# A change to a kernel

A Trainium2 kernel in raw Bass. Each change is traced through the code before it is run; then its result is given, and at the end why.

## The inputs

From the reference program:

~~~python
D_MODEL = 1024
BATCH = 1
SEQ = 512
DEPTH = 2
DEC_BATCH = 8
DEC_SEQ = 16
PAST_LEN = 256
CHUNK = 64
HEAD_DIM = 64
N_MLSTM_HEADS = 4
N_ATT_HEADS = 8
N_POOL_GROUPS = 4
POOL_GROUP_DIM = 64
POOL_WINDOWS = (2, 4, 8, 16)
POOL_HIST = 15
D_MLSTM = N_MLSTM_HEADS * HEAD_DIM
D_ATT = N_ATT_HEADS * HEAD_DIM
D_POOL = N_POOL_GROUPS * POOL_GROUP_DIM
D_MIX = D_MLSTM + D_ATT + D_POOL
N_IDX_HEADS = 4
D_IDX = 64
TOPK_MAX = 256
IDX_QBLK = 32
N_BUCKETS = 32
MAX_DISTANCE = 128
D_FF = 2816
N_EXPERTS = 8
TOP_K = 2
D_FF_EXPERT = 1408
N_DENSE = (DEPTH + 1) // 2
N_MOE = DEPTH // 2
D_IN = 4 * D_MLSTM + 2 * N_MLSTM_HEADS + 3 * D_ATT + N_IDX_HEADS * D_IDX + D_IDX + N_IDX_HEADS + D_POOL
FORGET_BIAS = 3.0
EPS = 1e-6
kernel_name = 'hybrid_streaming_mlstm_dsa_pool_step'
_drawn_inputs = setup_inputs
def setup_inputs(seed: int = 0) -> dict:
    key = jax.random.key(seed)
    keys = list(jax.random.split(key, 40))
    counter = [0]
    def nrm(shape, scale=1.0):
        k = keys[counter[0]]
        counter[0] += 1
        return jax.random.normal(k, shape, jnp.float32) * scale
    D = D_MODEL
    inputs = {
        'x_prompt': nrm((BATCH, SEQ, D)),
        'x_sample': nrm((DEC_BATCH, DEC_SEQ, D)),
        'c_prompt': nrm((BATCH, D)),
        'c_sample': nrm((DEC_BATCH, D)),
        'cache_k': nrm((DEPTH, DEC_BATCH, PAST_LEN, N_ATT_HEADS, HEAD_DIM)),
        'cache_v': nrm((DEPTH, DEC_BATCH, PAST_LEN, N_ATT_HEADS, HEAD_DIM)),
        'cache_kidx': nrm((DEPTH, DEC_BATCH, PAST_LEN, D_IDX)),
        'state_C': nrm((DEPTH, DEC_BATCH, N_MLSTM_HEADS, HEAD_DIM, HEAD_DIM), 0.5),
        'state_n': nrm((DEPTH, DEC_BATCH, N_MLSTM_HEADS, HEAD_DIM)),
        'state_m': nrm((DEPTH, DEC_BATCH, N_MLSTM_HEADS)),
        'state_pool': nrm((DEPTH, DEC_BATCH, POOL_HIST, D_POOL)),
        'rel_bias': nrm((N_BUCKETS, N_ATT_HEADS), 0.5),
        'norm_g': 1.0 + nrm((DEPTH, 2, D), 0.02),
        'w_ada': nrm((DEPTH, D, 6 * D), 0.5 * D ** -0.5),
        'b_ada': nrm((DEPTH, 6 * D), 0.02),
        'w_in': nrm((DEPTH, D, D_IN), D ** -0.5),
        'b_gates': jnp.concatenate([nrm((DEPTH, N_MLSTM_HEADS), 0.1),
                                    FORGET_BIAS + nrm((DEPTH, N_MLSTM_HEADS), 0.1)], axis=-1),
        'w_pool': nrm((DEPTH, N_POOL_GROUPS, POOL_GROUP_DIM, POOL_GROUP_DIM), POOL_GROUP_DIM ** -0.5),
        'pool_scale': 1.0 + nrm((DEPTH, D_POOL), 0.02),
        'w_out': nrm((DEPTH, D_MIX, D), D_MIX ** -0.5),
        'w1': nrm((N_DENSE, D, D_FF), D ** -0.5),
        'w3': nrm((N_DENSE, D, D_FF), D ** -0.5),
        'w2': nrm((N_DENSE, D_FF, D), D_FF ** -0.5),
        'w_router': nrm((N_MOE, D, N_EXPERTS), D ** -0.5),
        'b_router': nrm((N_MOE, N_EXPERTS), 0.01),
        'we1': nrm((N_MOE, N_EXPERTS, D, D_FF_EXPERT), D ** -0.5),
        'we3': nrm((N_MOE, N_EXPERTS, D, D_FF_EXPERT), D ** -0.5),
        'we2': nrm((N_MOE, N_EXPERTS, D_FF_EXPERT, D), D_FF_EXPERT ** -0.5),
        'final_g': 1.0 + nrm((D,), 0.02),
    }
    return inputs
def setup_inputs(seed=0):
    import zlib
    import numpy as np
    out = dict(_drawn_inputs(seed))
    spreads = {}
    factors = {'pool_scale': 4.941, 'b_router': 5.067, 'final_g': 2.933}
    for name, (base, spread) in spreads.items():
        noise = np.random.default_rng([zlib.crc32(name.encode()), seed]).standard_normal(out[name].shape)
        drawn = base * np.exp(spread * noise) if base else spread * noise
        out[name] = __import__('jax').numpy.asarray(drawn.astype(out[name].dtype))
    for name, factor in factors.items():
        out[name] = (out[name] * factor).astype(out[name].dtype)
    return out
~~~

## The kernel

This version passes the check below. Parts that the changes do not touch are left out, as marked.

~~~python
import math
from contextlib import ExitStack
import numpy as np
import concourse.bass as bass
from concourse import mybir
P = 128
D = 1024
KD = D // P
TP = 512
NB, TS = 8, 16
T = TP + NB * TS
NT = T // P
NTP = TP // P
DEPTH = 2
# ... lines 15 to 23 left out
FE = 1408
NF = FE // P
NE = 8
RIDERS = 32
PASS = P + RIDERS
LEAST_RIDDEN = LEAST_PLAIN = 3
LEAST_PASSES = NE
MOST_RIDDEN = (2 * T - NE) // PASS + NE
MOST_PASSES = MOST_RIDDEN + LEAST_RIDDEN
MAX_PASSES = MOST_PASSES + 1
HALF = T // 2
# ... lines 35 to 37 left out
MARK = -3e38
# ... lines 39 to 44 left out
NSLOT = 4
SLOT = 2816
REGION = 16384
SCRATCH = 4684
# ... lines 49 to 52 left out
ADA_FIRST = 8
# ... lines 54 to 78 left out
TRIPS_AT, RIDDEN_TRIPS_AT = 31, 30
# ... lines 80 to 88 left out
RESIDUALS_BEFORE = {"out0": 0, "dense": 8, "out1": 24}
# ... lines 90 to 107 left out
    half, exact = NBUK // 2, NBUK // 4
# ... lines 109 to 127 left out
    def add(self, name, n=1):
# ... lines 129 to 132 left out
        if self.i is None or name not in self.step:
            return c
        return self.i * self.step[name] + (c - self.first * self.step[name])
    def enter(self, i, steps, first=0):
        self.i, self.step, self.first = i, steps, first
# ... lines 138 to 163 left out
def build(nc, a, c, o, d):
# ... lines 165 to 171 left out
    AX = mybir.AxisListType.X
    ctx = ExitStack()
    with ctx:
        def sb(name, shape):
            return ctx.enter_context(nc.sbuf_tensor(name, shape, F32))
        def sem(name):
            return ctx.enter_context(nc.semaphore(name))
        def along(ap, axis, n):
            u = ap.unsqueeze(axis)
            s = list(u.shape)
            s[axis] = n
            return u.broadcast_to(s)
        XT = sb("residual_t", [P, KD, T])
        MOD = sb("modulation_t", [P, DEPTH, 6 * KD, 1 + NB])
        VEC = sb("vectors_t", [P, 2 * P])
        ident = sb("ident", [P, P])
# ... lines 188 to 201 left out
        TABLE = ctx.enter_context(nc.sbuf_tensor("token_table", [P, 2, MAX_PASSES], I32))
        PASSES = ctx.enter_context(nc.sbuf_tensor("passes", [1, 32], I32))
        IDX = ctx.enter_context(nc.sbuf_tensor("pass_tokens", [P, 2], I32))
        NOTE = ctx.enter_context(nc.sbuf_tensor("wait_carriers", [P, 2], F32))
        CT9 = sb("conditions_t", [P, KD, 32])
        SUM4 = sb("group_sums", [P, 1 + NB])
        hidden_memory = nc.sbuf_tensor("hidden_t", [P, KD, T], F32)
        HT = hidden_memory.__enter__()
        scratch_memory = nc.sbuf_tensor("scratch", [P, SCRATCH], F32)
        TMP = scratch_memory.__enter__()
        mix_memory = nc.sbuf_tensor("mix_t", [P, KD, T], F32)
        MIX = mix_memory.__enter__()
# ... lines 214 to 216 left out
        REG = region_memory.__enter__()
# ... lines 218 to 221 left out
        def carver(t):
            at = [0]
            def carve(*shape, parts=P):
                n = int(np.prod(shape))
                v = t[0:parts, at[0]:at[0] + n]
                at[0] += n
                assert at[0] <= t.shape[1], at[0]
                names = "abcd"[:len(shape)]
                if len(shape) > 1:
                    v = v.rearrange(f"p ({' '.join(names)}) -> p {' '.join(names)}",
                                    **{k: s for k, s in zip(names[1:], shape[1:])})
                return v
            return carve
        HTf = HT[:, :, :].rearrange("p k t -> p (k t)")
# ... lines 236 to 251 left out
        _, DENSE_PRODUCT, _, SG = r(NF, HALF), r(NF, HALF), r(2, SLOT), r(2, HALF)
        r = carver(REG)
        _, _, _, PRODUCT, SGM = r(FE), r(6, FE), r(2 * NF, P), r(FE), r(FE)
        SGM_RIDERS, PRODUCT_RIDERS = r(RIDER_COLS), r(RIDER_COLS)
        h = carver(HTf)
        GR, YB = h(D), h(D)
        HRB = carver(MIX[:, :, :].rearrange("p k t -> p (k t)"))(NT, D)
# ... lines 259 to 264 stand in the diff
        GATE_DIAGONALS = r(2, NT, P)
        r = carver(REG)
        XIN, CIN, ROWS = r(NT, D), r(D, parts=1 + NB), r(2, P)
# ... lines 268 to 280 left out
        MQM, CPR, CTP = g(2, NB, P), g(MH, HD, parts=HD + 1), g(2, HD + 1)
# ... lines 282 to 292 left out
        QM, _, RL = MQM, g(2 * NB * P + 512), g(2, TP)
# ... lines 294 to 315 left out
        NTS, _ = g(P), g(2 * TP)
# ... lines 317 to 319 left out
        XGS, DENSE_XGS = (x.rearrange("p (k t) -> p k t", k=KD) for x in (REG[:, 3400:3400 + KD * P], TMP[:, 3072:3072 + KD * P]))
        g = carver(REG[:, 13312:])
        SS, SQ, DENSE_NTS, DIAG, NT2 = g(T), g(T), g(P), g(NT, P), g(2, TP)
        ROOTS = DIAG.rearrange("p t j -> p (t j)")
        ROOT, SQUARES, TOKEN_ROOT = (VEC[:, 160 + NT * i:160 + NT * (i + 1)] for i in range(3))
# ... lines 325 to 339 stand in the diff
        scratch_memory.__exit__(None, None, None)
        hidden_memory.__exit__(None, None, None)
        lower_memory = nc.sbuf_tensor("hidden_lower_parts", [P, KD, T], F32R)
        ZL = lower_memory.__enter__()
# ... lines 344 to 347 left out
        _, HI_IN_SCRATCH = z(SCRATCH - 3 * FE), z(3, FE)
        upper_memory = nc.sbuf_tensor("upper_parts", [P, KD, T], F32R)
        ZH = upper_memory.__enter__()
# ... lines 351 to 359 left out
        _, HI_IN_REGION, ACTH, ACTL = r(FE), r(6, FE), r(NF, P), r(NF, P)
# ... lines 361 to 363 left out
        MIXH, OUT_WHI = r(KD, T), r(2, KD * 256)
        MIXL = ZH
# ... lines 366 to 377 left out
        ctx.enter_context(nc.sbuf_tensor("before_expert_lower", [P, before_ring], F32))
        ERL = ctx.enter_context(nc.sbuf_tensor("expert_lower", [P, NPLACE, FE], F32R))
        ctx.enter_context(nc.sbuf_tensor("after_expert_lower", [P, NSLOT * SLOT + REGION - NPLACE * FE], F32))
        PS = ctx.enter_context(nc.psum_tensor("banks", [P, 8, 512], F32))
        for_act, for_dve = sem("banks_for_act"), sem("banks_for_dve")
        act_drained, dve_drained = sem("act_drained"), sem("dve_drained")
        stage_done = sem("stage_done")
        act_link, dve_link = sem("act_link"), sem("dve_link")
# ... lines 386 to 391 left out
        squares_ready, squares_added, residual_ready = sem("squares_ready"), sem("squares_added"), sem("residual_ready")
        root_ready, diag_ready = sem("root_ready"), sem("diag_ready")
        scaled_ready, modulated = sem("scaled_ready"), sem("modulated")
        sample_modulated = sem("sample_modulated")
# ... lines 396 to 416 left out
        k_rows_out = [sem("k_rows_out0"), sem("k_rows_out1")]
# ... lines 418 to 424 stand in the diff
        gathered_in, tokens_copied, tokens_known = sem("gathered_in"), sem("tokens_copied"), sem("tokens_known")
# ... lines 426 to 428 left out
        rows_turned, rows_rounded, rows_split = sem("rows_turned"), sem("rows_rounded"), sem("rows_split")
        product_turned, moe_product_rounded, product_split = sem("product_turned"), sem("moe_product_rounded"), sem("product_split")
        down_summed, moe_y_ready = sem("down_summed"), sem("moe_y_ready")
        riders_in, riders_turned, riders_ready = sem("riders_in"), sem("riders_turned"), sem("riders_ready")
# ... lines 433 to 440 left out
        moe_y_out, spare_filled = sem("moe_y_out"), sem("spare_filled")
# ... lines 442 to 448 left out
        before = [1] * ADA_FIRST
# ... lines 450 to 465 left out
        tiles = lambda t: slice(t * P, (t + 1) * P)
        halves = lambda half: slice(half * HALF, (half + 1) * HALF)
        SAMPLE = slice(TP, T)
        sel_at = lambda t: P * t * (t + 1) // 2
        def mod(l, i, k):
            return MOD[:, l, i * KD + k, :]
# ... lines 472 to 591 left out
        def _(pool):
            def load(s, *pairs):
                for dst, src in pairs:
                    pool.dma_start(dst, src).then_inc(s, 16)
# ... lines 596 to 619 left out
            for l in range(DEPTH):
# ... lines 621 to 674 left out
                after(f"sample_att{l}")
                load(pool_in,
# ... lines 677 to 682 stand in the diff
                           else o["new_k_sample"][l, :, :, :, :].rearrange("b t h d -> (b t) (h d)"))
                    load(k_rows_out[t % 2], (dst, KOUT[:, t, :]))
# ... lines 685 to 688 left out
                     (o["new_pool_prompt"][l, 0, :, :], PUO[P - HIST:P, 0, :]))
                for b in range(NB):
# ... lines 691 to 716 stand in the diff
                    def gather_riders():
                        pool.indirect_dma_start(GR_RIDERS[0:RIDERS, :], None, d["h_rows"],
                                                bass.IndirectOffsetOnAxis(ap=IDX[0:RIDERS, 1:2], axis=0),
                                                bounds_check=T - 1).then_inc(riders_in, 16)
                    def store_y(at, ready):
                        pool.wait_ge(moe_y_ready, ready)
                        pool.dma_start(y_of[at, 0:P, :].rearrange("i p n -> p (i n)"), YB[:, :]).then_inc(moe_y_out, 16)
                    def store_riders(at, ready):
                        pool.wait_ge(rider_y_ready, ready)
# ... lines 726 to 746 stand in the diff
                    with pool.Fori(0, ridden) as i:
                        steady(i, True)
                        store_riders(bass.ds(i, 1), i + 1)
                    for more in range(2):
                        steady(ridden + more, False)
                        store_riders(bass.ds(ridden + more, 1), ridden + (more + 1))
                    with pool.Fori(ridden + 2, trips) as i:
# ... lines 754 to 760 stand in the diff
                    after(f"ffn{l}")
                    for t in range(NT):
                        for dst, slot in ((YA, SLOT1), (YC, SLOT2)):
                            pool.indirect_dma_start(
                                dst[:, t, :], None, d["y_rows"],
                                bass.IndirectOffsetOnAxis(ap=slot[:, t:t + 1], axis=0),
                                bounds_check=MAX_PASSES * PASS - 1).then_inc(pair_in[t], 16)
# ... lines 768 to 772 left out
        def _(pe):
            n = Tally()
            holder = [None] * 8
            signals = {"act": (for_act, act_drained), "dve": (for_dve, dve_drained)}
            release = [False]
            def wait(s, value):
                pe.wait_ge(s, value)
            def take(s, inc=1):
                wait(s, n.add(s.name, inc))
            def claim(*banks):
                for b in banks:
                    if holder[b]:
                        wait(*holder[b])
                        holder[b] = None
            def hand(ins, who, *banks):
                ready, drained = signals[who]
                ins.then_inc(ready, 1)
                done = (drained, n.add(drained.name))
                for b in banks:
                    holder[b] = done
                return done
            def mm(out, lhsT, rhs, first, last):
                return nc.tensor.matmul(out, lhsT, rhs, start=first, stop=last)
            def tr(out, in_):
                k = in_.shape[0]
                return nc.tensor.transpose(out, in_, ident[0:k, 0:k])
# ... lines 799 to 896 left out
            def spread_roots():
                claim(6, 7)
                take(diag_ready)
                hand(mm(PS[:, 6, :], ones[:, :], DIAG[:, 0:NTP, :].rearrange("p t j -> p (t j)"), True, True), "dve", 6)
                hand(mm(PS[:, 7, 0:P], ones[:, :], DIAG[:, NTP, :], True, True), "dve", 7)
# ... lines 902 to 920 left out
            for l in range(DEPTH):
# ... lines 922 to 1233 left out
                def out_products(m, ks):
# ... lines 1235 to 1241 left out
                    for k in ks:
# ... lines 1243 to 1245 left out
                        begin, _ = product(PS[:, b, 0:HALF], w, [x[:, k, 0:HALF] for x in (MIXH, MIXL)], k == 0, k == KD - 1)
                        _, ins = product(PS[:, b + 1, 0:HALF], w, [x[:, k, HALF:] for x in (MIXH, MIXL)], k == 0, k == KD - 1)
# ... lines 1248 to 1259 left out
                out_products(0, MIXED)
                wait(pool_in, 48 * (l + 1))
# ... lines 1262 to 1267 stand in the diff
                    claim(4 + k)
                    hand(pool_products(k, slice(0, TP), PS[:, 4 + k, :]), "act", 4 + k)
# ... lines 1270 to 1288 left out
                    n.add(weights_in[(q + j) % NSLOT].name, 16)
                q += OUT_CHUNKS
# ... lines 1291 to 1346 stand in the diff
                    release[0] = False
                    ridden = pe.value_load(PASSES[0:1, RIDDEN_TRIPS_AT:RIDDEN_TRIPS_AT + 1],
                                           min_val=LEAST_RIDDEN - 2, max_val=MOST_RIDDEN - 2)
                    trips = pe.value_load(PASSES[0:1, TRIPS_AT:TRIPS_AT + 1], min_val=LEAST_PASSES - 2, max_val=MOST_PASSES - 2)
# ... lines 1351 to 1362 left out
                    def turn_rows(half, bank):
# ... lines 1364 to 1369 left out
                        ins.then_inc(rows_turned, 1)
# ... lines 1371 to 1625 left out
        def _(act):
            n = Tally()
            def take(s, inc=1):
                act.wait_ge(s, n.add(s.name, inc))
            def func(out, in_, f, **kw):
                return nc.scalar.activation(out, in_, f, **kw)
            def copy(out, in_):
                return func(out, in_, ACT.Copy)
            def drained(ins):
                ins.then_inc(act_drained, 1)
            def link(ins):
                ins.then_inc(act_link, 1)
                take(act_link)
            def also(s):
                act.drain().then_inc(s, 1)
# ... lines 1641 to 1718 left out
            def modulate(k, gain, shift, at=slice(0, TP)):
                take(scaled_ready)
                func(HT[:, k, at], NT2[:, k % 2, 0:at.stop - at.start], ACT.Identity, scale=gain, bias=shift)\
                    .then_inc(modulated, 1)
                n.add("modulated")
# ... lines 1724 to 1734 left out
            for l in range(DEPTH):
# ... lines 1736 to 1953 left out
                stage(f"out{l}")
# ... lines 1955 to 1972 stand in the diff
                        take(for_act)
                        drained(copy(kept_rows(unit), PS[:, 4 + (2 * NT + u) % 4, :].rearrange("p (k c) -> p k c", c=P)))
                    stage(f"route{l}")
                if l % 2:
                    ridden = act.value_load(PASSES[0:1, RIDDEN_TRIPS_AT:RIDDEN_TRIPS_AT + 1],
                                            min_val=LEAST_RIDDEN - 2, max_val=MOST_RIDDEN - 2)
                    trips = act.value_load(PASSES[0:1, TRIPS_AT:TRIPS_AT + 1], min_val=LEAST_PASSES - 2, max_val=MOST_PASSES - 2)
                    riders = Tally()
                    place = 0
                    def upper(columns):
# ... lines 1983 to 1986 left out
                        copy(expert_upper(at)[:, 0:columns], ER[:, at, 0:columns]).then_inc(expert_rounded, 1)
# ... lines 1988 to 1990 left out
                    def turned_riders(bank):
                        act.wait_ge(riders_turned, riders.add("riders_turned"))
                        copy(XR[:, :, :].rearrange("p k t -> p (k t)"), PS[:, bank, 0:KD * RIDERS]).then_inc(riders_ready, 1)
# ... lines 1994 to 2146 left out
        def _(dve):
            n = Tally()
            v = nc.vector
            def take(s, inc=1):
                dve.wait_ge(s, n.add(s.name, inc))
            def link(ins):
                ins.then_inc(dve_link, 1)
                take(dve_link)
            def drained(ins, then_read=False):
                ins.then_inc(dve_drained, 1)
                k = n.add("dve_drained")
                if then_read:
                    dve.wait_ge(dve_drained, k)
            def also(s):
                dve.drain().then_inc(s, 1)
# ... lines 2162 to 2164 left out
            def copy(out, in_):
                return v.tensor_copy(out, in_)
            def tt(out, x, y, op):
                return v.tensor_tensor(out, x, y, op)
            def stt(out, x, s, y, op0, op1):
                return v.scalar_tensor_tensor(out=out, in0=x, scalar=s, in1=y, op0=op0, op1=op1)
# ... lines 2171 to 2192 left out
            def inverse_roots():
                take(root_ready)
                link(v.reciprocal(ROOT, ROOT))
                tt(DIAG[:, :, :], along(ident[:, :], 1, NT), along(ROOT, 2, P), ALU.mult).then_inc(diag_ready, 1)
            def roots_used():
                also(dve_drained)
                n.add("dve_drained")
                also(dve_drained)
                n.add("dve_drained")
# ... lines 2202 to 2214 left out
            def scale(k, at=slice(0, TP), roots=None):
                if k >= 2:
                    take(modulated)
                tt(NT2[:, k % 2, 0:at.stop - at.start], XT[:, k, at], (PS[:, 6, :] if roots is None else roots)[:, at], ALU.mult)                    .then_inc(scaled_ready, 1)
            def scaled():
                take(modulated, 2)
# ... lines 2221 to 2230 left out
            def sample_vectors(l, i):
                return along(MOD[:, l, i * KD:(i + 1) * KD, 1:], 3, TS)
            for l in range(DEPTH):
# ... lines 2234 to 2549 left out
                def lower(j):
                    take(weights_rounded)
                    tt(WRL[:, (at + j) % NSLOT, 0:KD * 256], WR[:, (at + j) % NSLOT, 0:KD * 256],
                       OUT_WHI[:, j % 2, :].bitcast(F32), ALU.subtract).then_inc(weights_split, 1)
                def lower_of_mix(k):
                    take(mix_rounded)
                    tt(MIXL[:, k, :], MIX[:, k, :], MIXH[:, k, :].bitcast(F32), ALU.subtract).then_inc(mix_split, 1)
                def sample_windows():
# ... lines 2558 to 2570 left out
                    for k in range(2):
                        ins = tt(out[:, k], out[:, k], U[:, k, :, HIST:end], ALU.subtract)
                    ins.then_inc(pooled_ready, 1)
                for k in range(2):
# ... lines 2575 to 2581 stand in the diff
                take(for_dve)
                drained(copy(KIO[:, :, :], PS[:, 2, 0:NT * HD].rearrange("p (t d) -> p t d", t=NT)))
# ... lines 2584 to 2590 stand in the diff
                drained(copy(PUO[:, :, :], PS[:, 7, :].rearrange("p (i c) -> p i c", i=2)))
                also(small_rows_ready)
                for k in (6, 7):
                    lower_of_mix(k)
                for m in range(KD):
# ... lines 2596 to 2600 left out
                    rest = TP - HALF
                    stt(XT[:, m, 0:HALF], PS[:, b, 0:HALF], gate[:, 0:1], XT[:, m, 0:HALF], ALU.mult, ALU.add)
                    stt(XT[:, m, HALF:TP], PS[:, b + 1, 0:rest], gate[:, 0:1], XT[:, m, HALF:TP], ALU.mult, ALU.add)
                    drained(tt(by_batch(NTS[:, :]), by_batch(PS[:, b + 1, rest:HALF]), along(gate[:, 1:], 2, TS), ALU.mult), True)
                    tt(XT[:, m, SAMPLE], XT[:, m, SAMPLE], NTS[:, :], ALU.add).then_inc(residual_ready, 1)
                    dve.wait_ge(residual_ready, RESIDUALS_BEFORE[f"out{l}"] + m + 1)
                    if 0 < m < KD - 1:
                        add_squares(f"out{l}", m)
                    if m == KD - 2:
                        for s in range(2):
                            dve.wait_ge(k_rows_out[s], 16 * K_ROWS[s] * (l + 1))
                        dve.wait_ge(tok_out, 16 * TOK_OUTS * (l + 1))
                        if l == 0:
# ... lines 2614 to 2621 stand in the diff
                        return tt(by_sample(rows), by_sample(XT[:, :, SAMPLE]), sample_vectors(l, 4), ALU.mult)
                    if step == 1:
                        return tt(rows, rows, along(roots, 1, KD), ALU.mult)
# ... lines 2625 to 2648 stand in the diff
                    tt(E2[:, :], TT8[:, :, 1], TT8[:, :, 0], ALU.subtract).then_inc(pair_diff_ready, 1)
                    copy(RT8[:, :, 0], TT8[:, :, 0])
                    link(copy(RU8[:, :, 0], TT8[:, :, 1]))
# ... lines 2652 to 2667 left out
                    drained(copy(CNT[:, :], PS[:, 3, 64:64 + NE]), True)
# ... lines 2669 to 2695 left out
                    link(stt(PLAIN_SLOT[:, :, :], BEHIND[:, :, :], 0.0, PLAIN_SLOT[:, :, :], ALU.is_ge, ALU.mult))
                    link(tt(SLOT_OF[:, :, :], SLOT_OF[:, :, :], PLAIN_SLOT[:, :, :], ALU.add))
                    tt(RM1[:, :, 0:NE], SLOT_OF[:, :, :], RM2[:, :, NE:], ALU.mult)
# ... lines 2699 to 2704 stand in the diff
                    link(v.reduce_sum(ETABF[:, :, :], ETAB[:, :, :, :], AX))
                    link(tt(ETABF[:, 0, :], ETABF[:, 0, :], ETABF[:, 1, :], ALU.add))
# ... lines 2707 to 2712 left out
                    copy(PASSES[:, RIDDEN_TRIPS_AT:TRIPS_AT + 1], TRIPSF[:, :])
                    copy(PASSES[:, 1:MOST_PASSES + 2], ETABF[:, 0, :])
# ... lines 2715 to 2736 stand in the diff
                                            min_val=LEAST_RIDDEN - 2, max_val=MOST_RIDDEN - 2)
                    trips = dve.value_load(PASSES[0:1, TRIPS_AT:TRIPS_AT + 1], min_val=LEAST_PASSES - 2, max_val=MOST_PASSES - 2)
# ... lines 2739 to 2749 left out
                    def lower_of_rows(half, bank):
                        take(rows_rounded)
                        ks = slice(4 * half, 4 * half + 4)
                        tt(XGL[:, ks, :].rearrange("p k t -> p (k t)"), PS[:, bank, :],
                           XGH[:, ks, :].rearrange("p k t -> p (k t)").bitcast(F32), ALU.subtract).then_inc(rows_split, 1)
                    def lower_of_product(part):
# ... lines 2756 to 2758 left out
                        tt(ACTL[:, fs, :].rearrange("p f t -> p (f t)"), PS[:, 4 + part, 0:end - first],
                           ACTH[:, fs, :].rearrange("p f t -> p (f t)").bitcast(F32), ALU.subtract).then_inc(product_split, 1)
# ... lines 2761 to 2832 left out
                    stage(f"ffn{l}")
                    def normalise_rows(t):
# ... lines 2835 to 2840 stand in the diff
                    for t in range(NT):
# ... lines 2842 to 2846 left out
                        tt(by_rows, by_rows, XT[:, :, tiles(t)], ALU.add).then_inc(tokens_summed, 1)
# ... lines 2848 to 2851 left out
                def lower_hidden(k):
                    take(hidden_rounded)
                    tt(XL[:, k, :], HT[:, k, 0:HALF], XH[:, k, :].bitcast(F32), ALU.subtract).then_inc(hidden_split, 1)
# ... lines 2855 to 2954 left out
~~~

## The check

Each version is built for the chip and then run in the instruction-level simulator with its race detector on. The run must end, and the outputs must be finite and agree with the reference within bounds. A version can fail by a data race, a semaphore race, a deadlock, NaN or inf, wrong values, a read of memory that it has not written, or a refusal by the build. The simulator fills memory that was never written with NaN and refuses most reads of bytes that still belong to an earlier tile. The race detector takes semaphore waits and drains, with what follows from them, as order. Queue order serves between TensorE's matmuls and transposes, except in the row-tile case below; on another engine it does not order a compute instruction's write after an earlier compute instruction's read, whatever the distance. It also counts as data races, when nothing orders them, two engines on one PSUM bank and 32-partition quadrant, reads included; two matmuls from different row tiles of one tiling mode into one bank and quadrant; and two Pool instructions in which different Q7 cores both read or both write the same 16 partitions, the cores being counted from each operand's start partition. A wait on an engine's compute instruction covers its earlier compute instructions. Most reads of SBUF or PSUM bytes last written under another tensor's name are refused, padding included.

## Change 1, to the kernel above

~~~diff
--- before.py
+++ after.py
@@ -259,6 +259,8 @@
         r = carver(MIX[:, :, :].rearrange("p k t -> p (k t)"))
         _, XR, ACTR, GR_RIDERS, YB_RIDERS = r(2 * KD, P), r(KD, RIDERS), r(3, P), r(D), r(D // 4)
         GATE_ROWS, GATES_SPREAD = h(2, D), h(KD, P)
+        h = carver(HTf)
+        SHIFT_ROWS, _, SHIFT_SPREAD = h(2, D), h(2, D), h(KD, P)
         FINAL_ROW = SEL[:, 0:D]
         r = carver(REG)
         YA, YC = r(NT, D), r(NT, D)
@@ -325,15 +327,17 @@
         g = carver(TMP)
         RLG, RM1, RM2, RMK = g(NT, 16), g(NT, 16), g(NT, 16), g(NT, 8)
         TT8, RT8, RU8, E2, GA, GB = g(NT, 8), g(NT, 8), g(NT, 8), g(NT), g(NT), g(NT)
-        BRB, WRT, BEFORE, PNUM, TOKF = g(NE), g(KD, 32), g(P), g(MOST_PASSES + 1, parts=1), g(NT)
+        BRB, WRT, BEFORE, PNUM, TOKF = g(NE), g(KD, NE), g(P), g(MOST_PASSES + 1, parts=1), g(NT)
+        SNUM, PFIRST, WRT_GAINED, LOGIT_SHIFTS = g(PASS), g(MAX_PASSES + 1), g(KD, NE), g(NT, NE)
         MS, MSUM, SLOT_OF, S12 = g(NT, NE), g(NT + 1, NE), g(NT, NE), g(2, NT)
         S1F, S2F = S12[:, 0, :], S12[:, 1, :]
-        LOGT, SNUM, PFIRST, REST = g(T), g(PASS), g(MAX_PASSES + 1), g(2, NT)
+        REST = g(2, NT)
         REACHED, OF_PASS, OF_REST = g(2, NT, MAX_PASSES + 1), g(2, NT, MAX_PASSES), g(2, NT, PASS)
         CNT, OVER, BEYOND = g(NE), g(NE), g(NE)
         OF_KIND, CUM, OFF, PASSES_OF = g(2, NE), g(2, NE), g(2, NE), g(2)
         BEHIND, STEPS, PLAIN_SLOT = g(NT, NE), g(NT, NE), g(NT, NE)
         ETAB, ETABF, TRIPSF = g(2, MOST_PASSES + 1, NE, parts=1), g(2, MOST_PASSES + 1, parts=1), g(2, parts=1)
+        GAIN_DIAGONALS = TMP[:, SCRATCH - KD * P:].rearrange("p (k c) -> p k c", k=KD)
         region_memory.__exit__(None, None, None)
         ring_memory.__exit__(None, None, None)
         mix_memory.__exit__(None, None, None)
@@ -418,7 +422,9 @@
         router_in, pair_diff_ready, pair_exp_ready = sem("router_in"), sem("pair_diff_ready"), sem("pair_exp_ready")
         silu_ready, ffn_act_ready = sem("silu_ready"), sem("ffn_act_ready")
         h_rows_ready, h_rows_out = sem("h_rows_ready"), sem("h_rows_out")
-        logits_out, one_hots_ready, table_ready = sem("logits_out"), sem("one_hots_ready"), sem("table_ready")
+        router_gains_ready, sample_gained, rows_scaled = sem("router_gains_ready"), sem("sample_gained"), sem("rows_scaled")
+        shift_rows_ready, final_row_in = sem("shift_rows_ready"), sem("final_row_in")
+        one_hots_ready, table_ready = sem("one_hots_ready"), sem("table_ready")
         masks_ready, slots_ready = sem("masks_ready"), sem("slots_ready")
         gates_summed, ups_summed = sem("gates_summed"), sem("ups_summed")
         silu_made, product_made = sem("silu_made"), sem("product_made")
@@ -677,6 +683,12 @@
                      (PHI[:, :, :], a["state_pool"][l, :, :, :].rearrange("b t (k c) -> (b t) k c", c=P)),
                      (WP[0:HD, :, :], a["w_pool"][l, 0::2, :, :].rearrange("k c d -> c k d")),
                      (WP[HD:P, :, :], a["w_pool"][l, 1::2, :, :].rearrange("k c d -> c k d")))
+                if l % 2:
+                    load(router_in,
+                         (WRT[:, :, :], a["w_router"][l // 2, :, :].rearrange("(k p) e -> p k e", p=P)),
+                         (BRB[:, :], a["b_router"][l // 2:l // 2 + 1, :].broadcast_to([P, NE])),
+                         (BEFORE[:, :], c["before"]), (PNUM[:, :], c["pass_numbers"]), (TOKF[:, :], c["token_ids"]),
+                         (SNUM[:, :], c["slot_numbers"]), (PFIRST[:, :], c["pass_firsts"]))
                 for t in range(NT):
                     pool.wait_ge(k_rows_ready, l * NT + t + 1)
                     dst = (o["new_k_prompt"][l, 0, tiles(t), :, :].rearrange("t h d -> t (h d)") if t < NTP
@@ -691,26 +703,21 @@
                     load(tok_out, (o["new_pool_sample"][l, b, :, :], PUO[(b + 1) * TS - HIST:(b + 1) * TS, 1, :]))
                 if l % 2:
                     after(f"out{l}")
-                    load(router_in,
-                         (WRT[:, :, 0:NE], a["w_router"][l // 2, :, :].rearrange("(k p) e -> p k e", p=P)),
-                         (BRB[:, :], a["b_router"][l // 2:l // 2 + 1, :].broadcast_to([P, NE])),
-                         (BEFORE[:, :], c["before"]), (PNUM[:, :], c["pass_numbers"]), (TOKF[:, :], c["token_ids"]),
-                         (SNUM[:, :], c["slot_numbers"]), (PFIRST[:, :], c["pass_firsts"]),
-                         (FINAL_ROW, a["final_g"].rearrange("(one n) -> one n", one=1).broadcast_to([P, D])))
+                    pool.wait_ge(shift_rows_ready, 1)
                     for t in range(NT):
-                        pool.wait_ge(h_rows_ready, t + 1)
+                        for half in range(2):
+                            at = slice(half * TP, (half + 1) * TP)
+                            pool.wait_ge(rows_scaled, 2 * t + half + 1)
+                            nc.gpsimd.tensor_tensor(HRB[:, t, at], HRB[:, t, at], SHIFT_ROWS[:, t // NTP, at], ALU.add)\
+                                .then_inc(h_rows_ready, 1)
+                        pool.wait_ge(h_rows_ready, 2 * t + 2)
                         load(h_rows_out if t < NTP else moe_y_out, (d["h_rows"][tiles(t), :], HRB[:, t, :]))
-                    pool.wait_ge(table_ready, 1)
-                    pool.wait_ge(h_rows_out, 16 * NTP)
-                    pool.wait_ge(moe_y_out, 16)
-                    ridden = pool.value_load(PASSES[0:1, RIDDEN_TRIPS_AT:RIDDEN_TRIPS_AT + 1],
-                                             min_val=LEAST_RIDDEN - 2, max_val=MOST_RIDDEN - 2)
-                    trips = pool.value_load(PASSES[0:1, TRIPS_AT:TRIPS_AT + 1], min_val=LEAST_PASSES - 2, max_val=MOST_PASSES - 2)
                     y_of = d["y_rows"].rearrange("(i p) n -> i p n", p=PASS)
-                    def gather(at, known):
-                        nc.gpsimd.tensor_copy(IDX[:, :], TABLE[:, :, at].rearrange("p r i -> p (r i)")).then_inc(tokens_copied, 1)
+                    def know(columns, at, known):
+                        nc.gpsimd.tensor_copy(IDX[:, columns], TABLE[:, columns, at].rearrange("p r i -> p (r i)")).then_inc(tokens_copied, 1)
                         pool.wait_ge(tokens_copied, known)
                         nc.gpsimd.tensor_tensor(NOTE[:, 0:1], ident[:, 0:1], ident[:, 0:1], ALU.add).then_inc(tokens_known, 1)
+                    def gather():
                         pool.indirect_dma_start(GR[:, :], None, d["h_rows"],
                                                 bass.IndirectOffsetOnAxis(ap=IDX[:, 0:1], axis=0),
                                                 bounds_check=T - 1).then_inc(gathered_in, 16)
@@ -726,21 +733,34 @@
                         for g in range(4):
                             pool.dma_start(y_of[at, P:, 256 * g:256 * (g + 1)].rearrange("i p n -> p (i n)"),
                                            YB_RIDERS[32 * g:32 * (g + 1), :]).then_inc(rider_y_out, 16)
-                    for first in range(3):
-                        if first:
-                            pool.wait_ge(tokens_known, first)
-                            pool.wait_ge(rows_turned, 2 * first)
-                            pool.wait_ge(riders_turned, first)
-                        gather(slice(first, first + 1), first + 1)
+                    pool.wait_ge(table_ready, 1)
+                    pool.wait_ge(h_rows_out, 16 * NTP)
+                    pool.wait_ge(moe_y_out, 16)
+                    know(slice(0, 1), slice(0, 1), 1)
+                    gather()
+                    pool.wait_ge(table_ready, 2)
+                    know(slice(1, 2), slice(0, 1), 2)
+                    gather_riders()
+                    load(final_row_in, (FINAL_ROW, a["final_g"].rearrange("(one n) -> one n", one=1).broadcast_to([P, D])))
+                    ridden = pool.value_load(PASSES[0:1, RIDDEN_TRIPS_AT:RIDDEN_TRIPS_AT + 1],
+                                             min_val=LEAST_RIDDEN - 2, max_val=MOST_RIDDEN - 2)
+                    trips = pool.value_load(PASSES[0:1, TRIPS_AT:TRIPS_AT + 1], min_val=LEAST_PASSES - 2, max_val=MOST_PASSES - 2)
+                    for first in (1, 2):
+                        pool.wait_ge(tokens_known, first + 1)
+                        pool.wait_ge(rows_turned, 2 * first)
+                        pool.wait_ge(riders_turned, first)
+                        know(slice(0, 2), slice(first, first + 1), first + 2)
+                        gather()
                         gather_riders()
                     def steady(i, ridden_gather):
-                        pool.wait_ge(tokens_known, i + 3)
+                        pool.wait_ge(tokens_known, i + 4)
                         pool.wait_ge(rows_turned, i * 2 + 6)
                         if ridden_gather:
                             pool.wait_ge(riders_turned, i + 3)
                         else:
                             pool.wait_ge(riders_in, ridden * 16 + 48)
-                        gather(bass.ds(i + 3, 1), i + 4)
+                        know(slice(0, 2), bass.ds(i + 3, 1), i + 5)
+                        gather()
                         if ridden_gather:
                             gather_riders()
                         store_y(bass.ds(i, 1), i * 2 + 4)
@@ -754,7 +774,7 @@
                         steady(i, False)
                     store_y(bass.ds(trips, 1), trips * 2 + 4)
                     store_y(bass.ds(trips + 1, 1), trips * 2 + 6)
-                    pool.wait_ge(tokens_known, trips + 3)
+                    pool.wait_ge(tokens_known, trips + 4)
                     pool.wait_ge(moe_y_out, trips * 16 + 48)
                     pool.wait_ge(rider_y_out, ridden * 64 + 144)
                     nc.gpsimd.tensor_tensor(NOTE[:, 0:1], ident[:, 0:1], ident[:, 0:1], ALU.add)
@@ -1262,6 +1282,13 @@
                 claim(6)
                 for k in range(2):
                     ins = tr(PS[:, 6, k * NB * HIST:(k + 1) * NB * HIST], PHI[:, k, :])
+                if l % 2:
+                    take(router_in, 112)
+                    take(router_gains_ready)
+                    for kind in range(2):
+                        for k in range(KD):
+                            columns = SHIFT_SPREAD[:, k, :] if kind else MOD[:, l, 3 * KD + k, 0:1].broadcast_to([P, P])
+                            ins = mm(PS[:, 6, 256 + kind * NE:256 + (kind + 1) * NE], columns, WRT[:, k, :], k == 0, k == KD - 1)
                 hand(ins, "dve", 6)
                 take(pooled_ready)
                 for k in range(2):
@@ -1291,56 +1318,63 @@
                 pe.drain().then_inc(weights_used, 1)
                 release[0] = False
                 sums_of_squares(f"out{l}")
+                if l % 2:
+                    wait(residual_ready, RESIDUALS_BEFORE[f"out{l}"] + KD)
+                    wait(router_gains_ready, 2)
+                    claim(1)
+                    for t in range(NT):
+                        if t == NTP:
+                            take(sample_gained)
+                        for k in range(KD):
+                            ins = mm(PS[:, 1, t * NE:(t + 1) * NE], XT[:, k, tiles(t)] if t < NTP else XGS[:, k, :],
+                                     WRT_GAINED[:, k, :] if t < NTP else WRT[:, k, :], k == 0, k == KD - 1)
+                    hand(ins, "dve", 1)
                 stage(f"out{l}")
-                spread_roots()
+                if l % 2 == 0:
+                    spread_roots()
                 if l % 2:
-                    take(router_in, 128)
-                    claim(0, 1)
-                    for k in range(KD):
-                        wait(modulated, 4 * KD + k + 1)
-                        at = slice(32 * (k % 4), 32 * (k % 4 + 1))
-                        mm(PS[at, 0, :], WRT[:, k, :], HT[:, k, 0:TP], k < 4, k >= 4)
-                    wait(sample_modulated, 6)
-                    for k in range(KD):
-                        at = slice(32 * (k % 4), 32 * (k % 4 + 1))
-                        ins = mm(PS[at, 1, 0:P], WRT[:, k, :], HT[:, k, SAMPLE], k < 4, k >= 4)
-                    hand(ins, "act", 0, 1)
-                    def turn_hidden(t):
+                    for u, b in enumerate((2, 3, 6, 7)):
+                        kind, half = divmod(u, 2)
+                        claim(b)
+                        for j in range(4):
+                            k = 4 * half + j
+                            columns = SHIFT_SPREAD[:, k, :] if kind else MOD[:, l, 3 * KD + k, 0:1].broadcast_to([P, P])
+                            ins = mm(PS[:, b, tiles(j)], columns, ident[:, :], True, True)
+                        hand(ins, "act", b)
+                    def turn_gained(t):
                         for half in range(2):
                             b = 4 + (2 * t + half) % 4
                             claim(b)
-                            for k in range(4):
-                                ins = tr(PS[:, b, tiles(k)], HT[:, 4 * half + k, tiles(t)])
+                            for j in range(4):
+                                k = 4 * half + j
+                                if t < NTP:
+                                    ins = mm(PS[:, b, tiles(j)], XT[:, k, tiles(t)], GAIN_DIAGONALS[:, k, :], True, True)
+                                else:
+                                    ins = tr(PS[:, b, tiles(j)], XGS[:, k, :])
                             hand(ins, "act", b)
-                    turn_hidden(0)
-                    take(logits_out)
-                    claim(2)
-                    for t in range(NT):
-                        ins = mm(PS[:, 2, t * NE:(t + 1) * NE], LOGT[:, tiles(t)], SUM4[:, 0:NE], True, True)
-                    hand(ins, "dve", 2)
-                    turn_hidden(1)
-                    turn_hidden(2)
+                    turn_gained(0)
+                    turn_gained(1)
                     take(masks_ready)
                     claim(3)
                     mm(PS[:, 3, 0:NT * NE], BEFORE[:, :], MS[:, :, :].rearrange("p t e -> p (t e)"), True, False)
                     mm(PS[:, 3, 0:NT * NE], ones[:, :], MSUM[:, 0:NT, :].rearrange("p t e -> p (t e)"), False, True)
                     hand(mm(PS[:, 3, 64:64 + NE], ones[:, :], MSUM[:, NT, :], True, True), "dve", 3)
-                    turn_hidden(3)
-                    turn_hidden(4)
+                    for t in range(2, NT):
+                        turn_gained(t)
                     for u, (t, half) in enumerate(EARLY_ROWS):
                         b = 4 + (2 * NT + u) % 4
                         claim(b)
                         for j in range(4):
                             ins = tr(PS[:, b, tiles(j)], XT[:, 4 * half + j, tiles(t)])
                         hand(ins, "act", b)
-                    take(one_hots_ready)
-                    claim(0, 1)
                     for b, rest in enumerate((slice(0, P), slice(P, PASS))):
+                        take(one_hots_ready)
+                        claim(b)
                         for i in range(2):
                             for t in range(NT):
                                 ins = mm(PS[0:rest.stop - rest.start, b, 0:MAX_PASSES], OF_REST[:, i, t, rest], OF_PASS[:, i, t, :],
                                          i == t == 0, i == 1 and t == NT - 1)
-                    hand(ins, "dve", 0, 1)
+                        hand(ins, "dve", b)
                     stage(f"route{l}")
                 if l % 2:
                     holder[:] = [None] * 8
@@ -1955,18 +1989,17 @@
                 if l == 0:
                     upper_of_dense(0, 2)
                 if l % 2:
-                    for k in range(KD):
-                        modulate(k, mod(l, 4, k)[:, 0:1], mod(l, 3, k)[:, 0:1])
-                if l % 2:
-                    take(for_act)
-                    copy(LOGT[:, 0:TP], PS[:, 0, :])
-                    drained(copy(LOGT[:, TP:], PS[:, 1, 0:P]))
-                    also(logits_out)
+                    for u, b in enumerate((2, 3, 6, 7)):
+                        kind, half = divmod(u, 2)
+                        take(for_act)
+                        drained(copy(SHIFT_ROWS[:, kind, half * TP:(half + 1) * TP], PS[:, b, :]))
+                    also(shift_rows_ready)
                     for t in range(NT):
                         for half in range(2):
                             take(for_act)
-                            drained(copy(HRB[:, t, half * TP:(half + 1) * TP], PS[:, 4 + (2 * t + half) % 4, :]))
-                        also(h_rows_ready)
+                            drained(func(HRB[:, t, half * TP:(half + 1) * TP], PS[:, 4 + (2 * t + half) % 4, :], ACT.Identity,
+                                         scale=ROOT[:, t:t + 1]))
+                            also(rows_scaled)
                     take(pair_diff_ready)
                     func(E2[:, :], E2[:, :], ACT.Exp).then_inc(pair_exp_ready, 1)
                     for u, unit in enumerate(EARLY_ROWS):
@@ -2575,7 +2608,9 @@
                     ins = copy(by_batch(POOL_ROWS[:, k, :]), PUS[:, k, :, HIST:])
                 ins.then_inc(pool_rows_ready, 1)
                 if l % 2:
-                    v.memset(WRT[:, :, :], 0.0)
+                    by_token = lambda i: along(MOD[:, l, i * KD:(i + 1) * KD, 1:], 3, TS)
+                    copy(SHIFT_SPREAD.rearrange("p k (b t) -> p k b t", t=TS), by_token(3)).then_inc(router_gains_ready, 1)
+                    tt(GAIN_DIAGONALS, along(ident[:, :], 1, KD), along(MOD[:, l, 4 * KD:5 * KD, 0], 2, P), ALU.mult)
                 lower(0)
                 for k in range(6):
                     lower_of_mix(k)
@@ -2584,7 +2619,13 @@
                 take(for_dve)
                 for k in range(2):
                     ins = copy(PUS[:, k, :, 0:HIST], PS[:, 6, k * NB * HIST:(k + 1) * NB * HIST].rearrange("p (b t) -> p b t", b=NB))
+                if l % 2:
+                    dve.wait_ge(router_in, 112)
+                    tt(LOGIT_SHIFTS[:, 0:NTP, :], along(PS[:, 6, 256:256 + NE], 1, NTP), along(BRB[:, :], 1, NTP), ALU.add)
+                    ins = tt(LOGIT_SHIFTS[:, NTP, :], PS[:, 6, 256 + NE:256 + 2 * NE], BRB[:, :], ALU.add)
                 drained(ins, True)
+                if l % 2:
+                    tt(WRT_GAINED[:, :, :], WRT[:, :, :], along(MOD[:, l, 4 * KD:5 * KD, 0], 2, NE), ALU.mult).then_inc(router_gains_ready, 1)
                 sample_windows()
                 lower(1)
                 take(for_dve)
@@ -2614,8 +2655,13 @@
                             lower_of_dense(0, 0)
                             lower_of_dense(0, 1)
                 if l % 2:
-                    tt(by_sample(XGS), by_sample(XT[:, :, SAMPLE]), sample_vectors(l, 4), ALU.mult)
-                inverse_roots()
+                    tt(by_sample(XGS), by_sample(XT[:, :, SAMPLE]), sample_vectors(l, 4), ALU.mult).then_inc(sample_gained, 1)
+                    for x in (RLG, RT8, RU8):
+                        v.memset(x[:, :, :], MARK)
+                    take(root_ready)
+                    link(v.reciprocal(ROOT, ROOT))
+                else:
+                    inverse_roots()
                 stage(f"out{l}")
                 def sample_step(step, rows, roots):
                     if step == 0:
@@ -2625,24 +2671,12 @@
                     return tt(by_sample(HT[:, :, SAMPLE]), by_sample(rows), sample_vectors(l, 3), ALU.add)
                 if l == 0:
                     lower_of_dense(0, 2)
-                take(for_dve)
+                if l % 2 == 0:
+                    take(for_dve)
                 if l % 2:
-                    for k in range(KD):
-                        scale(k)
-                        if k == 2:
-                            take(for_dve)
-                            link(sample_step(1, XGS, PS[:, 7, 0:P]))
-                        if k == 3:
-                            sample_step(2, XGS, None).then_inc(sample_modulated, 1)
-                    scaled()
-                    roots_used()
-                if l % 2:
-                    dve.wait_ge(router_in, 128 * (l // 2 + 1))
-                    for x in (RLG, RT8, RU8):
-                        link(v.memset(x[:, :, :], MARK))
                     take(for_dve)
-                    drained(tt(RLG[:, :, 0:NE], PS[:, 2, 0:NT * NE].rearrange("p (t e) -> p t e", t=NT),
-                               along(BRB[:, :], 1, NT), ALU.add), True)
+                    drained(tt(RLG[:, :, 0:NE], PS[:, 1, 0:NT * NE].rearrange("p (t e) -> p t e", t=NT), along(ROOT, 2, NE), ALU.mult), True)
+                    link(tt(RLG[:, :, 0:NE], RLG[:, :, 0:NE], LOGIT_SHIFTS[:, :, :], ALU.add))
                     for t in range(NT):
                         ins = v.max(TT8[:, t, :], RLG[:, t, 0:NE])
                     link(ins)
@@ -2699,6 +2733,15 @@
                     link(tt(RM1[:, :, NE:], SLOT_OF[:, :, :], RMK[:, :, :], ALU.mult))
                     v.reduce_sum(S1F[:, :], RM1[:, :, 0:NE], AX)
                     v.reduce_sum(S2F[:, :], RM1[:, :, NE:], AX)
+                    link(tt(REACHED[:, :, :, :], along(S12[:, :, :], 3, MAX_PASSES + 1),
+                            along(along(PFIRST[:, :], 1, NT), 1, 2), ALU.is_ge))
+                    tt(OF_PASS[:, :, :, :], REACHED[:, :, :, 0:MAX_PASSES], REACHED[:, :, :, 1:], ALU.subtract)
+                    link(v.reduce_sum(REST[:, :, :], REACHED[:, :, :, 1:], AX))
+                    tt(OF_PASS[:, :, :, :], OF_PASS[:, :, :, :], along(along(TOKF[:, :], 1, 2), 3, MAX_PASSES), ALU.mult)
+                    link(stt(REST[:, :, :], REST[:, :, :], -float(PASS), S12[:, :, :], ALU.mult, ALU.add))
+                    for rest in (slice(0, P), slice(P, PASS)):
+                        tt(OF_REST[:, :, :, rest], along(along(SNUM[:, rest], 1, NT), 1, 2),
+                           along(REST[:, :, :], 3, rest.stop - rest.start), ALU.is_equal).then_inc(one_hots_ready, 1)
                     for kind in range(2):
                         ins = tt(ETAB[:, kind, :, :], along(CUM[0:1, kind, :], 1, MOST_PASSES + 1), along(PNUM[:, :], 2, NE), ALU.is_le)
                     link(ins)
@@ -2715,22 +2758,16 @@
                     copy(SLOT1[:, :], S1F[:, :])
                     copy(SLOT2[:, :], S2F[:, :])
                     also(slots_ready)
-                    link(tt(REACHED[:, :, :, :], along(S12[:, :, :], 3, MAX_PASSES + 1),
-                            along(along(PFIRST[:, :], 1, NT), 1, 2), ALU.is_ge))
-                    tt(OF_PASS[:, :, :, :], REACHED[:, :, :, 0:MAX_PASSES], REACHED[:, :, :, 1:], ALU.subtract)
-                    link(v.reduce_sum(REST[:, :, :], REACHED[:, :, :, 1:], AX))
-                    link(stt(REST[:, :, :], REST[:, :, :], -float(PASS), S12[:, :, :], ALU.mult, ALU.add))
-                    tt(OF_REST[:, :, :, :], along(along(SNUM[:, :], 1, NT), 1, 2), along(REST[:, :, :], 3, PASS), ALU.is_equal)
-                    link(tt(OF_PASS[:, :, :, :], OF_PASS[:, :, :, :], along(along(TOKF[:, :], 1, 2), 3, MAX_PASSES), ALU.mult))
-                    also(one_hots_ready)
+                    take(for_dve)
+                    drained(copy(TABLE[:, 0, :], PS[:, 0, 0:MAX_PASSES]))
+                    also(table_ready)
+                    take(for_dve)
+                    drained(copy(TABLE[0:RIDERS, 1, :], PS[0:RIDERS, 1, 0:MAX_PASSES]))
+                    also(table_ready)
                     take(pair_exp_ready)
                     link(v.tensor_scalar(GA[:, :], E2[:, :], 1.0, None, ALU.add))
                     link(v.reciprocal(GA[:, :], GA[:, :]))
                     link(tt(GB[:, :], GA[:, :], E2[:, :], ALU.mult))
-                    take(for_dve)
-                    copy(TABLE[:, 0, :], PS[:, 0, 0:MAX_PASSES])
-                    drained(copy(TABLE[0:RIDERS, 1, :], PS[0:RIDERS, 1, 0:MAX_PASSES]))
-                    also(table_ready)
                     stage(f"route{l}")
                 if l % 2:
                     ridden = dve.value_load(PASSES[0:1, RIDDEN_TRIPS_AT:RIDDEN_TRIPS_AT + 1],
@@ -2835,6 +2872,7 @@
                         take(token_root_ready)
                         link(v.reciprocal(TOKEN_ROOT[:, t:t + 1], TOKEN_ROOT[:, t:t + 1]))
                         stt(YA[:, t, :], YA[:, t, :], TOKEN_ROOT[:, t:t + 1], FINAL_ROW, ALU.mult, ALU.mult).then_inc(y_rows_ready, 1)
+                    dve.wait_ge(final_row_in, 16)
                     for i, gate in enumerate((GA, GB)):
                         ins = tt(GATE_DIAGONALS[:, i, :, :], along(ident[:, :], 1, NT), along(gate[:, :], 2, P), ALU.mult)
                     ins.then_inc(diagonals_ready, 1)
~~~

### Trace

1. Hunks in order.
- Carvers: SHIFT_ROWS = HTf[0:2048], SHIFT_SPREAD = HTf[4096:5120]; TMP is recarved, with WRT narrowed and WRT_GAINED, LOGIT_SHIFTS, GAIN_DIAGONALS added.
- Semaphores: logits_out goes; router_gains_ready, sample_gained, rows_scaled, shift_rows_ready, final_row_in come.
- Pool: router loads move to after `sample_att1`; Pool adds the shifts to HRB; `gather` is split into `know` and `gather`; FINAL_ROW loads later; tokens_known counts rise by one.
- PE: shift logits in bank 6 columns 256:272, logits in bank 1, shift rows in banks 2, 3, 6, 7, `turn_gained` in banks 4 to 7, one-hot products handed one bank at a time.
- ACT: `modulate` goes for l = 1; shift copies and scaled row copies come.
- DVE: SHIFT_SPREAD, GAIN_DIAGONALS, LOGIT_SHIFTS, WRT_GAINED; logits scaled by ROOT; REACHED to OF_REST moved up behind the S1F and S2F sums; TABLE copied in two parts; a wait on final_row_in.

2. TMP space, in words. MOST_RIDDEN = 1272 // 160 + 8 = 15, MOST_PASSES = 18, MAX_PASSES = 19. RLG to GB end at 415; BRB, WRT, BEFORE, PNUM, TOKF end at 639; SNUM, PFIRST, WRT_GAINED, LOGIT_SHIFTS end at 923; MS to S12 at 1061; REST at 1071; REACHED 200, OF_PASS 190, OF_REST 1600 end at 3061; the remaining names end at 3599. GAIN_DIAGONALS starts at 4684 - 1024 = 3660. No overlap among them. Other tenants of TMP and HTf during `out1` are left out, so that part cannot be settled.

3. Bank 6. The transposes fill 2 × 120 = 240 columns and the new groups sit at 256:264 and 264:272, each finished before the next starts. PE takes router_in 112, and seven loads give 7 × 16 = 112. DVE issues the SHIFT_SPREAD copy with `.then_inc(router_gains_ready, 1)` before it waits for bank 6, so there is no cycle. DVE's two additions each read one PSUM operand and BRB, and `drained(ins, True)` stands before the bank is reused. Closed.

4. Are GAIN_DIAGONALS and WRT_GAINED ready for PE? `wait(router_gains_ready, 2)` is met by the WRT_GAINED instruction, which follows GAIN_DIAGONALS on DVE; a wait on an engine's compute instruction covers its earlier compute instructions. Residuals: 24 + 8 = 32 matches `RESIDUALS_BEFORE["out1"] + KD`. XGS is covered by `take(sample_gained)`. The logits are r·(x·gW) + (shift·W + b), which is the same algebra as before. Closed.

5. Hands against takes for l = 1. Without `spread_roots`, `roots_used` and the scale calls, PE's next "dve" hand is bank 1, and DVE's next `take(for_dve)` reads bank 1. The two dve_drained increments of `roots_used` go together with the two hands they answered. PE's "act" order is banks 2, 3, 6, 7, then rows t = 0 to 4, then early rows; ACT takes them in that order. The counts agree.

6. Does ACT read ROOT before DVE has inverted it? `link(v.reciprocal(ROOT, ROOT))` precedes DVE's `stage("out1")`. The body of `stage` is left out, but ACT reads PASSES directly after `stage(f"route{l}")` although DVE writes it, which indicates that a stage orders the engines. The unlinked RLG, RT8 and RU8 memsets are also covered by that link before they are rewritten. No fault shown.

7. Pool rows. `rows_scaled` is raised once per half: t = 0 waits for 1 and 2, t = 2 for 5 and 6, t = 4 for 9 and 10. `t // NTP` picks row 0 for t = 0 to 3 and row 1 for t = 4. Both operands are SBUF, which the Trainium skill's GPSIMD page requires, since that engine has no PSUM access. `pool.wait_ge(h_rows_ready, 2 * t + 2)` precedes each store.

8. Tokens. The first two `know` calls bring the count to 1 and 2; first = 1 waits for 2 and raises it to 3; first = 2 waits for 3 and raises it to 4; steady i = 0 waits for 4 and copies to 5; trip i waits for i + 4; the end waits for trips + 4. Is the second write of NOTE ordered after the first? The second `know` waits for tokens_copied 2, raised by an instruction after the first NOTE write, so yes. IDX column 1 is disjoint from the column that the first gather reads. FINAL_ROW is guarded by `dve.wait_ge(final_row_in, 16)`.

9. The moved one-hot block. The lines now run:
`v.reduce_sum(S1F[:, :], RM1[:, :, 0:NE], AX)`
`v.reduce_sum(S2F[:, :], RM1[:, :, NE:], AX)`
`link(tt(REACHED[:, :, :, :], along(S12[:, :, :], 3, MAX_PASSES + 1), ...`.
S1F and S2F are `S12[:, 0, :]` and `S12[:, 1, :]`. Is there a wait between the sums and the reading of S12? Neither sum carries an increment. The nearest earlier wait is the link on `tt(RM1[:, :, NE:], ...)`, which stands before both sums. The link on REACHED waits only after REACHED has been issued, so it cannot order REACHED's own read.

10. What ordered this before? The two sums were followed by the ETAB pair and `link(ins)`, and the REACHED block came later still. A wait on ETAB covered the sums. The move places REACHED ahead of that link, and the diff shows these lines contiguously, so no left-out line can hold a wait. The VectorE page of the Trainium skill says that the pipeline drain after an operation does not make a read after a write on the same engine safe, and reports stale values from consecutive operations. S2F is written by the instruction directly in front of the reader: bytes TMP[1056:1061] are written and then read with nothing between them.

11. The rest of the block. The OF_PASS subtraction is covered by the link on the REST sum before OF_PASS is multiplied in place; the in-place REST update is linked before OF_REST. PE's first `take(one_hots_ready)` covers OF_PASS. TABLE's two parts each have `for_dve`, `drained` and a drain with `table_ready`. S12 is the only missing edge found.

12. Ranking. The unordered read of S12 is present on every schedule, since the same two sums and comparison are always issued back to back in l = 1. On a chip it could also give wrong slots, but the race detector should report the access first. Aliases of TMP and HTf in left-out lines remain unsettled and rank below it. The forecast is a data race on DVE between the S2F (and S1F) sum and the REACHED comparison.

Verdict before the run: it fails with a data race (chance of passing: 4 in 100).

### Result

The version failed with a data race.

~~~text
RaceCondition: Single-core race (core 0)
READ(scratch) without proper synchronization with prior op WRITE(scratch) which is DVE instruction #1472, but this READ is only synchronized with DVE instructions through #1471.
Prior Instruction I-20347 : DVE TensorReduce wait:S[dve_link]>=475 out=[dt.float32@scratch_set+1051:[[4684, 128], [1, 5]]] in=[dt.float32@scratch_set+80:[[4684, 128], [16, 5], [1, 8]]] op=AluOpType.add axis=AxisListType.X 
Current Instruction I-20349 : DVE TensorTensor out=[dt.float32@scratch_set+1071:[[4684, 128], [1, 200]]] in=[dt.float32@scratch_set+1051:[[4684, 128], [1, 10], [0, 20]], dt.float32@scratch_set+799:[[4684, 128], [0, 2], [0, 5], [1, 20]]] op=AluOpType.is_ge  update:S[dve_link]++1
~~~

## Trying a fix

Steps 9 and 10 found this. The prior TensorReduce writes S1F at 1051; the current TensorTensor reads S12 there and writes REACHED at 1071. The repair needs one wait after both sums; linking the S2F sum also covers the earlier S1F sum.

~~~diff
--- before.py
+++ after.py
@@ -2733,5 +2733,5 @@
                     link(tt(RM1[:, :, NE:], SLOT_OF[:, :, :], RMK[:, :, :], ALU.mult))
                     v.reduce_sum(S1F[:, :], RM1[:, :, 0:NE], AX)
-                    v.reduce_sum(S2F[:, :], RM1[:, :, NE:], AX)
+                    link(v.reduce_sum(S2F[:, :], RM1[:, :, NE:], AX))
                     link(tt(REACHED[:, :, :, :], along(S12[:, :, :], 3, MAX_PASSES + 1),
                             along(along(PFIRST[:, :], 1, NT), 1, 2), ALU.is_ge))
~~~

The link makes DVE wait for the S2F sum, and that wait covers the S1F sum before REACHED is issued. The `dve_link` counts come from the tally and follow by themselves; no space is added. The remaining block already has its links. The main risk is a second fault hidden behind this one, in the Pool token sequence, the split TABLE copies or a left-out alias of TMP; the printed counts and waits speak against it. Chance of passing: 86 in 100.

The patched version passed the check.

The pass confirms that one link behind the second sum orders both sums before REACHED. It cures the fault and keeps the whole change; it gives up only issuing REACHED before the sums complete, which was the fault. The patched version was not run on a chip. The forecast says that printed counts and waits speak against a left-out alias of TMP; no printed line settles such aliases, but the simulator reported none. Placing the ETAB pair and its `link(ins)` ahead of REACHED, as they stood before the change, would also order the sums.

## Why change 1 failed

Before the change, `link(ins)` on the ETAB pair protected the sums. Harm on a chip is unclear: the page says one intervening DVE operation removed the stale read, and `S1F` has one. `S2F` is adjacent, but REACHED reads 100 elements of `S1F` first.

The trace in hindsight. The forecast of a data race was right, and steps 9 and 10 decided it. Step 2's sums agree with the message: PFIRST at 799, S12 at 1051, REACHED at 1071. Step 12 names `S2F` and, in brackets, `S1F`; the printed pair is `S1F` with REACHED. Step 6 rested on the left-out body of `stage`, and step 2 left aliases of TMP and HTf open. The patched version adds only the one link, so the simulator found no fault in those places. The trace named no second fault. Step 10 calls TMP[1056:1061] bytes; the indices count fp32 words, as in step 2.

To carry over. When a block of VectorE instructions is moved earlier, check for each operand which later link or wait had covered its producers. A link on the consumer itself comes too late for the consumer's own reads.
